# A change to a kernel

A Trainium2 kernel in Tile for eight cores. Each change is traced through the code before it is run; then its result is given, and at the end why.

## The inputs

From the reference program:

~~~python
D_MODEL = 2048
BATCH = 1
SEQ = 256
DEPTH = 2
GRID_W = 64
CTX_LEN = 256
N_MIXERS = 3
HEAD_DIM = 128
N_HEADS = D_MODEL // HEAD_DIM
N_KV_HEADS = 4
GQA_GROUP = N_HEADS // N_KV_HEADS
Q_BLOCK = 128
ROPE_THETA = 10000.0
D_FF = -(-8 * D_MODEL // (3 * 256)) * 256
HYENA_EMB = 33
HYENA_ORDER = 64
HYENA_FAST_DECAY = 0.3
HYENA_SLOW_DECAY = 1.5
HYENA_TARGET = 1e-2
N_MOD = 6
NORM_EPS = 1e-6
F32 = jnp.float32
kernel_name = 'hybrid_hyena_shortconv_gqa_dit_trunk'
_drawn_inputs = setup_float32
def setup_float32(seed: int = 0) -> dict:
    key = jax.random.key(0)
    n_a = len(range(0, DEPTH, N_MIXERS))
    n_b = len(range(1, DEPTH, N_MIXERS))
    n_c = len(range(2, DEPTH, N_MIXERS))
    keys = iter(jax.random.split(key, 40))
    def nrm(shape, scale):
        return jax.random.normal(next(keys), shape, F32) * scale
    d, f = D_MODEL, D_FF
    qkv_cols = (N_HEADS + 2 * N_KV_HEADS) * HEAD_DIM
    return {
        'x': nrm((BATCH, SEQ, d), 1.0),
        'c': nrm((BATCH, d), 1.0),
        'ctx': nrm((BATCH, CTX_LEN, d), 1.0),
        'c_ctx': nrm((d,), 1.0),
        'norm1_g': 1.0 + nrm((DEPTH, d), 0.02),
        'norm2_g': 1.0 + nrm((DEPTH, d), 0.02),
        'w_mod': nrm((DEPTH, d, N_MOD * d), 0.5 * d ** -0.5),
        'b_mod': nrm((DEPTH, N_MOD * d), 0.02),
        'ffn_w_gate': nrm((DEPTH, d, f), d ** -0.5),
        'ffn_w_up': nrm((DEPTH, d, f), d ** -0.5),
        'ffn_w_down': nrm((DEPTH, f, d), f ** -0.5),
        'hy_w_in': nrm((n_a, d, 3 * d), d ** -0.5),
        'hy_b_in': nrm((n_a, 3 * d), 0.02),
        'hy_short_w': nrm((n_a, 3, 3 * d), 3 ** -0.5),
        'hy_short_b': nrm((n_a, 3 * d), 0.02),
        'hy_f_w1': nrm((n_a, HYENA_EMB, HYENA_ORDER), HYENA_EMB ** -0.5),
        'hy_f_b1': nrm((n_a, HYENA_ORDER), 0.1),
        'hy_f_w2': nrm((n_a, HYENA_ORDER, HYENA_ORDER), HYENA_ORDER ** -0.5),
        'hy_f_b2': nrm((n_a, HYENA_ORDER), 0.1),
        'hy_f_w3': nrm((n_a, HYENA_ORDER, HYENA_ORDER), HYENA_ORDER ** -0.5),
        'hy_f_b3': nrm((n_a, HYENA_ORDER), 0.1),
        'hy_f_w4': nrm((n_a, HYENA_ORDER, 2 * d), 0.01),
        'hy_f_freq': 1.0 + nrm((n_a, HYENA_ORDER), 0.02),
        'hy_skip': nrm((n_a, d), 1.0),
        'hy_w_out': nrm((n_a, d, d), d ** -0.5),
        'hy_b_out': nrm((n_a, d), 0.02),
        'sc_w_in': nrm((n_b, d, 3 * d), d ** -0.5),
        'sc_conv_w': nrm((n_b, 3, d), 3 ** -0.5),
        'sc_w_out': nrm((n_b, d, d), d ** -0.5),
        'at_w_qkv': nrm((n_c, d, qkv_cols), d ** -0.5),
        'at_q_g': 1.0 + nrm((n_c, HEAD_DIM), 0.02),
        'at_k_g': 1.0 + nrm((n_c, HEAD_DIM), 0.02),
        'at_w_o': nrm((n_c, d, d), d ** -0.5),
        'final_g': 1.0 + nrm((d,), 0.02),
    }
def setup_float32(seed=0):
    import zlib
    import numpy as np
    out = dict(_drawn_inputs(seed))
    spreads = {}
    factors = {'norm1_g': 2.882,
     'norm2_g': 6.739,
     'hy_b_in': 3.446,
     'hy_short_b': 3.93,
     'hy_f_b1': 3.921,
     'hy_f_b2': 3.534,
     'hy_f_b3': 2.883,
     'hy_f_freq': 8.0,
     'hy_b_out': 45.847,
     'final_g': 8.09}
    for name, (base, spread) in spreads.items():
        noise = np.random.default_rng([zlib.crc32(name.encode()), seed]).standard_normal(out[name].shape)
        drawn = base * np.exp(spread * noise) if base else spread * noise
        out[name] = jnp.asarray(drawn.astype(out[name].dtype))
    for name, factor in factors.items():
        out[name] = (out[name] * factor).astype(out[name].dtype)
    return out
def setup_inputs():
    return {k: jnp.asarray(v).astype(jnp.bfloat16) for k, v in setup_float32(0).items()}
~~~

## The kernel

This version passes the check below. Parts that the changes do not touch are left out, as marked.

~~~python
import math
import ml_dtypes
import numpy as np
import concourse.bass as bass
import concourse.tile as tile
from concourse import mybir
BF = mybir.dt.bfloat16
F32 = mybir.dt.float32
I32 = mybir.dt.int32
ACT = mybir.ActivationFunctionType
ALU = mybir.AluOpType
AX = mybir.AxisListType
ALL = ("core_a", "core_b", "hbm")
D = 2048
T = 256
FS = 704
EPS = 1e-6
GROUP = [list(range(8))]
V_BMOD, V_N1, V_N2, V_BIN, V_SW, V_SB, V_SKIP, V_BOUT, V_SCW, V_FG = (
    0, 12, 14, 16, 19, 28, 31, 32, 33, 36)
NV = 37
def input_shard_spec():
# ... lines 23 to 34 left out
def _consts():
# ... lines 36 to 39 left out
    C = np.cos(ang)
    S = np.sin(ang)
# ... lines 42 to 55 left out
    return dict(fwd=b(fwd), wf=wf, zT=np.ascontiguousarray(z.T), decay=b(decay),
                idb=b(np.eye(128)), idf=np.eye(128, dtype=np.float32))
def chunk(t0, n, pieces=None):
    st = n + 2 + (n % 2)
    pieces = pieces or [(t0, n)]
    return dict(t0=t0, n=n, st=st, pieces=pieces, L=2 * st + 2 * len(pieces))
def kernel(tc, ins, outs):
    nc = tc.nc
    with tc.manual_schedule(engines={mybir.EngineType.PE, mybir.EngineType.SP, mybir.EngineType.Pool}):
        _body(tc, nc, ins, outs[0])
def _body(tc, nc, ins, out):
    v_, s_, t_ = nc.vector, nc.scalar, nc.tensor
    cst = {k: nc.inline_tensor(a, name=f"c_{k}") for k, a in _consts().items()}
    pools = []
    def open_pool(cm):
        pools.append(cm)
        return cm.__enter__()
    one = open_pool(tc.sbuf_pool(name="one", bufs=1))
    wk = open_pool(tc.sbuf_pool(name="wk", bufs=2))
# ... lines 75 to 78 left out
    def bank(shape=None, dt=F32):
        return pm.tile(shape or [128, 512], dt, name="mm", tag="mm")
    def misc(shape=None, dt=F32):
        return px.tile(shape or [128, 512], dt, name="ms", tag="ms")
    wdma, held = [], []
    def load(dst, src, depth=4):
        i = nc.sync.dma_start(out=dst, in_=src)
        if held:
            tc.add_manual_dep(
                i.ins, held.pop().ins.name,
                mybir.DependencyInfo(mybir.DependencyClass.Sync, mybir.DependencyReason.DATA), reason="message first")
        if len(wdma) >= depth:
            tc.add_manual_dep(
# ... lines 92 to 96 left out
    hA = w8p.tile([128, 4096], BF, name="w8", tag="w8")
    hB = w8p.tile([128, 4096], BF, name="w8", tag="w8")
    xtok = w8p.tile([128, 4096], BF, name="w8", tag="w8")[:].rearrange("p (a c) -> p a c", a=2)
    nc.sync.dma_start(out=xtok[:, 0, :], in_=ins["x"][0, 0:128, :])
    pid = nc.sync.partition_id()
    def cols(ap, k):
        return ap[:, bass.ds(pid * 256 + k * D, 256)] if k is not None else ap[:, bass.ds(pid * 256, 256)]
    g_ = nc.gpsimd
    c_row = one.tile([16, 128], BF, name="c_row")
    s_.dma_start(out=c_row[:], in_=ins["c"].rearrange("o (k p) -> (o k) p", p=128))
    idb = one.tile([128, 128], BF, name="idb")
    s_.dma_start(out=idb[:], in_=cst["idb"][:, :])
    vr0 = one.tile([16, 256], BF, name="vr0")
    s_.dma_start(out=vr0[V_N1:V_N1 + 2, :], in_=ins["norm1_g"][:, :])
    s_.dma_start(out=vr0[V_N2:V_N2 + 2, :], in_=ins["norm2_g"][:, :])
    fwd = hA[:, 0:1024].rearrange("p (a f) -> p a f", a=2)
    isn = hA[:, 1024:1536].rearrange("p (a f) -> p a f", a=2)
    wf = one.tile([128, 2], F32, name="wf")
    nc.gpsimd.dma_start(out=wf[:], in_=cst["wf"][:, :])
    x_tm = hB[:, 2048:2560].rearrange("p (a c) -> p a c", a=2)
    vrow = one.tile([NV - 16, 256], BF, name="vrow")
    def slot():
        return w8p.tile([128, 4096], BF, name="w8", tag="w8")
    wm, w_in, w_out, w_gu, w_dn = {}, {}, {}, {}, {}
    def load_cols(store, key, src, k):
        store[key] = v = slot()[:].rearrange("p (kt c) -> p kt c", c=256)
        s2 = src.rearrange("(kt p) c -> p kt c", p=128)
        for h in range(4):
            sl = s2[:, 4 * h:4 * h + 4, :]
            load(v[:, 4 * h:4 * h + 4, :], sl if k is None else sl[:, :, bass.ds(pid * 256 + k * D, 256)])
            yield
    def load_mod(l, k):
        yield from load_cols(wm, (l, k), ins["w_mod"][l], k)
    def load_in(l, k):
        yield from load_cols(w_in, (l, k), ins["hy_w_in" if l == 0 else "sc_w_in"][0], k)
    def load_out(l):
        yield from load_cols(w_out, l, ins["hy_w_out" if l == 0 else "sc_w_out"][0], None)
    def load_gu(l, gi):
        g = ins["ffn_w_gate"][l].rearrange("(kt p) c -> p kt c", p=128)
        u = ins["ffn_w_up"][l].rearrange("(kt p) c -> p kt c", p=128)
        for c0, w, step in (((0, 320, 4), (320, 384, 4))[gi],):
            t = wgp.tile([128, 16, 2 * w], BF, name=f"gu{gi}", tag=f"gu{gi}")
            w_gu[l, gi] = t
            for h in range(0, 16, step):
                hs = slice(h, h + step)
                load(t[:, hs, 0:w], g[:, hs, c0:c0 + w], 3)
                yield
                load(t[:, hs, w:2 * w], u[:, hs, c0:c0 + w], 3)
                yield
    TILE_ROWS = (0, 128, 256, 320, 448, 576)
# ... lines 147 to 198 left out
    KA = hB[:, 0:1024].rearrange("p (a f) -> p a f", a=2)
    KB = hB[:, 1024:2048].rearrange("p (a f) -> p a f", a=2)
# ... lines 201 to 206 left out
    s_.dma_start(out=zT, in_=cst["zT"][:, :])
    fw1 = one.tile([33, 64], BF, name="fw1")
    g_.dma_start(out=fw1[:], in_=ins["hy_f_w1"][0])
    fv_row = one.tile([4, 64], BF, name="fv_row")
    fw23 = one.tile([64, 2, 64], BF, name="fw23")
    for i, nm in enumerate(("hy_f_b1", "hy_f_b2", "hy_f_b3", "hy_f_freq")):
        g_.dma_start(out=fv_row[i:i + 1, :], in_=ins[nm][:, :])
    g_.dma_start(out=fw23[:, 0, :], in_=ins["hy_f_w2"][0])
    g_.dma_start(out=fw23[:, 1, :], in_=ins["hy_f_w3"][0])
    idf = one.tile([128, 128], F32, name="idf")
    def vr(i, n):
        return vrow[i - 16:i - 16 + n, :]
# ... lines 219 to 258 left out
    g_.dma_start(out=vr(V_SKIP, 1), in_=ins["hy_skip"][:, :])
    g_.dma_start(out=vr(V_BOUT, 1), in_=ins["hy_b_out"][:, :])
    g_.dma_start(out=vr(V_SCW, 3), in_=ins["sc_conv_w"][0])
    g_.dma_start(out=vr(V_FG, 1), in_=ins["final_g"].rearrange("(o c) -> o c", o=1))
    pieces = stream()
    def feed(n, hold=None):
        while len(wdma) < n:
            next(pieces)
        if hold is not None:
            held.append(hold)
    feed(10)
    v_.tensor_copy(idf[:], idb[:])
    ones_b = one.tile([128, 1], BF, name="ones_b")
    v_.memset(ones_b[:], 1.0)
    ones_f = one.tile([128, 128], F32, name="ones_f")
    v_.memset(ones_f[:], math.sqrt(D))
    sc = one.tile([128, 16], BF, name="sc")
# ... lines 276 to 278 left out
    xs = one.tile([128, 2, 256], F32, name="xs")
    def own_x():
        for j in range(2):
            p = misc([128, 1024], BF)
            for tt in range(2):
                t_.transpose(p[:, tt * 128:(tt + 1) * 128], x_tm[:, tt, j * 128:(j + 1) * 128], idb[:])
            v_.tensor_copy(xs[:, j, :], p[:, 0:256])
    vc = one.tile([128, 2, NV], F32, name="vc")
    def vcol(idx, j):
        return vc[:, j, idx:idx + 1]
    md = one.tile([128, 2, 12], F32, name="md")
    def mod_mm(l, k):
        w = wm[l, k]
        p = misc()
        for j in range(2):
            for kt in range(16):
                t_.matmul(p[:, j:j + 1], w[:, kt, j * 128:(j + 1) * 128], sc[:, kt:kt + 1],
                          start=kt == 0, stop=kt == 15)
        i = l * 6 + k
        v_.tensor_tensor(md[:, :, i:i + 1], p[:, 0:2].unsqueeze(2), vc[:, :, V_BMOD + i:V_BMOD + i + 1], ALU.add)
    gg = one.tile([128, 2, 4], F32, name="gg")
    def make_g(i, l, k, vbase):
        m = l * 6 + k
        v_.scalar_tensor_tensor(gg[:, :, i:i + 1], md[:, :, m:m + 1], 1.0, vc[:, :, vbase + l:vbase + l + 1],
                                ALU.add, ALU.mult)
    mdc = lambda l, k: [md[:, j, l * 6 + k:l * 6 + k + 1] for j in range(2)]
    ggc = lambda i: [gg[:, j, i:i + 1] for j in range(2)]
    CH_IN = chunk(0, 256, [(0, 128), (128, 128)])
    CH0 = [chunk(0, 129, [(0, 128), (128, 1)]), chunk(129, 127)]
    CH1 = [chunk(0, 128), chunk(128, 128)]
    XL = 272
    buf_a = one.tile([128, 2, 8 * XL], BF, name="buf_a")
    buf_b = one.tile([128, 2, 8 * XL], BF, name="buf_b")
    r_act = [one.tile([128, 8, 774], BF, name=f"ract{c}") for c in range(2)]
    r_in = buf_a[:].rearrange("p c f -> p (c f)")[:, 0:8 * 520].rearrange("p (r f) -> p r f", r=8)
    r_sh = one.tile([128, 8, 6], BF, name="r_sh")
    r_ya = [buf_a[:, c, :].rearrange("p (r f) -> p r f", r=8) for c in range(2)]
    r_yb = [buf_b[:, c, :].rearrange("p (r f) -> p r f", r=8) for c in range(2)]
    r_yl = [r_ya, r_yb]
    r_zl = [r_yb, r_act]
    def gather(cc, i, dst, src):
        inc = cc.remote_dma_broadcast_einops(dst, src, remote_sem=cc.sems[i], repeat="R p f -> S p R f")
        cc.wait_inc(cc.sems[i], inc, acquire=[dst])
    def scatter(cc, i, dst, src):
        inc = cc.remote_dma_broadcast_einops(dst, src, remote_sem=cc.sems[i], rearrange="R p S f -> S p R f")
        cc.wait_inc(cc.sems[i], inc, acquire=[dst])
    def send_x(x, g, sh, ch):
        n, st, t0, L = ch["n"], ch["st"], ch["t0"], ch["L"]
        snd = wk.tile([128, 530], BF, name="snd", tag="snd")
        sq = wk.tile([128, 2, 256], BF, name="sq", tag="sq")
        v_.memset(snd[:, 0:L].rearrange("p (a b) -> p a b", b=2)[:, st:, :], 0.0)
        for j in range(2):
            v_.memset(snd[:, j * st + n:(j + 1) * st], 0.0)
            if sh is not None:
                v_.tensor_copy(snd[:, j * st + n:j * st + n + 1], sh[j])
        for j in range(2):
            s_.activation(sq[:, j, 0:n], x[:, j, t0:t0 + n], ACT.Square)
            v_.tensor_scalar(snd[:, j * st:j * st + n], x[:, j, t0:t0 + n], g[j], None, ALU.mult)
        return snd, sq
    def send_ss(cc, i, dst, snd, sq, ch, hold=None):
        st, t0, L = ch["st"], ch["t0"], ch["L"]
        for q, (a, m) in enumerate(ch["pieces"]):
            p = misc()
            for j in range(2):
                t_.matmul(p[0:m, 0:1], sq[:, j, a - t0:a - t0 + m], ones_b[:], start=j == 0, stop=j == 1)
            o = 2 * st + 2 * q
            last = v_.tensor_copy(snd[0:m, o:o + 2].bitcast(F32), p[0:m, 0:1])
        if hold:
            feed(hold, last)
            feed(hold + 1)
        gather(cc, i, dst[:, :, 0:L].bitcast(F32), snd[:, 0:L].bitcast(F32))
    def rstd(ssv, npc, axis=AX.X):
        rs = wk.tile([128, 2], F32, name="rs", tag="rs")
        v_.tensor_reduce(rs[:, 0:npc], ssv, axis, ALU.add)
        h = wk.tile([128, 2], F32, name="rsh", tag="rsh")
        v_.tensor_scalar(h[:, 0:npc], rs[:, 0:npc], D * EPS, 0.5, ALU.add, ALU.mult)
        y = wk.tile([128, 2], F32, name="rsy", tag="rsy")
        v_.tensor_scalar(y[:, 0:npc].bitcast(I32), h[:, 0:npc].bitcast(I32), -0.5, float(0x5F376908 - (1 << 22)),
                         ALU.mult, ALU.add)
        for cst_ in (1.50087896, 1.50000057):
            for q in range(npc):
                v_.scalar_tensor_tensor(rs[:, q:q + 1], y[:, q:q + 1], h[:, q:q + 1], y[:, q:q + 1], ALU.mult, ALU.mult)
            v_.scalar_tensor_tensor(y[:, 0:npc], rs[:, 0:npc], cst_, y[:, 0:npc], ALU.subtract, ALU.mult)
        return y
    def rstd_prep(dst, ch, ssv=None):
        st, L = ch["st"], ch["L"]
        if ssv is None:
            ssv = dst[:, :, 2 * st:L].bitcast(F32).rearrange("p r i -> p i r")
        y = rstd(ssv, len(ch["pieces"]))
        dgs = []
        for q, (a, m) in enumerate(ch["pieces"]):
            dg = wk.tile([128, 128], F32, name="dg", tag=f"dg{q}")
            v_.tensor_scalar(dg[0:m, 0:m], idf[0:m, 0:m], y[0:m, q:q + 1], None, ALU.mult)
            dgs.append(dg)
        return dgs
    def rstd_rows(dgs, ch):
        n = ch["n"]
        rb = wk.tile([128, 256], F32, name="rb", tag="rb")
        p = misc()
        for q, (a, m) in enumerate(ch["pieces"]):
            o = a - ch["t0"]
            t_.matmul(p[:, o:o + m], ones_f[0:m, :], dgs[q][0:m, 0:m], start=True, stop=True)
        v_.tensor_copy(rb[:, 0:n], p[:, 0:n])
        return rb
    def rhs(dst, ch, kt, extra=0):
        R, j, st = kt // 2, kt % 2, ch["st"]
        return dst[:, R, j * st:j * st + ch["n"] + extra]
    F = {}
    def filt_layer(li):
        if li == 0:
            w1f = one.tile([33, 64], F32, name="w1f")
            v_.tensor_copy(w1f[:], fw1[:])
            w23f = one.tile([64, 2, 64], F32, name="w23f")
            fv = one.tile([64, 4], F32, name="fv")
            p = misc([128, 1024], BF)
            t_.transpose(p[0:64, 0:4], fv_row[:], idb[0:4, 0:4])
            v_.tensor_copy(fv[:], p[0:64, 0:4])
            v_.tensor_scalar(fv[:, 3:4], fv[:, 3:4], 1.0 / (2 * math.pi), None, ALU.mult)
            F.update(w1f=w1f, w23f=w23f, fv=fv, cur=zT)
        fv = F["fv"]
        p = misc()
        lhs = F["w1f"][:] if li == 0 else F["w23f"][:, li - 1, :]
        t_.matmul(p[0:64, 0:256], lhs, F["cur"], start=True, stop=True)
        arg = wk.tile([128, 256], F32, name="arg", tag="t1")[0:64, :]
        v_.tensor_scalar(arg, p[0:64, 0:256], fv[:, li:li + 1], fv[:, 3:4], ALU.add, ALU.mult)
        kk = wk.tile([128, 256], F32, name="kk", tag="ca")[0:64, :]
        v_.tensor_scalar(kk, arg, 12582912.0, None, ALU.add)
        v_.scalar_tensor_tensor(kk, kk, 12582912.0, arg, ALU.subtract, ALU.subtract)
        if li < 2:
            s_.activation(hd[li], kk, ACT.Sin, scale=-6.283185)
            F["cur"] = hd[li]
            if li == 0:
                v_.tensor_copy(F["w23f"][:], fw23[:])
        else:
            F["h"] = one.tile([64, 256], BF, name="h_bf")
            s_.activation(F["h"][:], kk, ACT.Sin, scale=-6.283185)
    def filt_time():
        for tt in range(2):
            p = misc()
            t_.matmul(p[:, 0:512], F["h"][:, tt * 128:(tt + 1) * 128], fw4.rearrange("h b c -> h (b c)"),
                      start=True, stop=True)
            v_.tensor_tensor(kf[:, tt, :], p[:, 0:256], decay[:, tt, :], ALU.mult)
            v_.tensor_tensor(kb[:, tt, :], p[:, 256:512], decay[:, tt, :], ALU.mult)
            if tt == 0:
                nc.gpsimd.memset(kb[0:1, 0, :], 0.0)
            s_.activation(nkb[:, tt, :], kb[:, tt, :], ACT.Copy, scale=-1.0)
    def inv_sines():
        nc.gpsimd.tensor_copy(isn[:, :, :], fwd[:, :, 256:512])
        nc.gpsimd.memset(isn[:, :, 0:1], 0.0)
        nc.gpsimd.memset(isn[0:1, 0, 0:256:2], 1.0)
        nc.gpsimd.memset(isn[0:1, 0, 1:256:2], -1.0)
    def filt_spec(ft):
        p = misc()
        cs, ss = slice(ft * 128, (ft + 1) * 128), slice(256 + ft * 128, 256 + (ft + 1) * 128)
        for o, sl, kk in ((0, cs, kb), (256, ss, nkb)):
            for tt in range(2):
                t_.matmul(p[:, o:o + 256], fwd[:, tt, sl], kf[:, tt, :], start=tt == 0, stop=False)
            for tt in range(2):
                t_.matmul(p[:, o:o + 256], fwd[:, tt, sl], kk[:, tt, :], start=False, stop=tt == 1)
        w = wf[:, ft:ft + 1]
        s_.activation(KA[:, ft, 0:256], p[:, 0:256], ACT.Copy, scale=w)
        s_.activation(KA[:, ft, 256:512], p[:, 0:256], ACT.Copy, scale=w)
        s_.activation(KB[:, ft, 0:256], p[:, 256:512], ACT.Copy, scale=w)
        v_.tensor_scalar(KB[:, ft, 256:512], p[:, 256:512], w, -1.0, ALU.mult, ALU.mult)
        if ft == 0:
            nc.gpsimd.memset(KB[0:1, 0, :], 0.0)
            p = misc()
            for q in range(4):
                t_.matmul(p[0:1, 0:256], fwd[:, q % 2, 256:257], (kf if q < 2 else kb)[:, q % 2, :],
                          start=q == 0, stop=q == 3)
            s_.activation(KA[0:1, 0, 256:512], p[0:1, 0:256], ACT.Copy, scale=wf[0:1, 0:1])
    def in_tile(l, dst, ch, k, j, extra):
        p = bank()
        n = ch["n"]
        for kt in range(16):
            t_.matmul(p[:, 0:n + extra], w_in[l, k][:, kt, j * 128:(j + 1) * 128],
                      rhs(dst, ch, kt, extra), start=kt == 0, stop=kt == 15)
        return p
    H = {}
    def hy_evac(p, k, j, rb):
        bias = wk.tile([128, 2], F32, name="hbias", tag=f"hb{k}")
        v_.tensor_tensor(bias[:, 0:1], p[:, 256:257], vcol(V_BIN + k, j), ALU.add)
        hf = wk.tile([128, 258], BF, name="hf", tag=f"hf{k}")
        v_.tensor_scalar(hf[:, 0:258:257], bias[:, 0:1].to_broadcast([128, 2]), -1.0, None, ALU.mult)
        v_.scalar_tensor_tensor(bias[:, 1:2], bias[:, 0:1], wsum[:, j, k:k + 1], vcol(V_SB + k, j), ALU.mult, ALU.add)
        v_.tensor_tensor(hf[:, 1:257], p[:, 0:256], rb[:], ALU.mult)
        return hf, bias
    def hy_conv(hb, k, j):
        hf, bias = hb
        u = H["u"]
        p = bank()
        for tap in range(3):
            t_.matmul(p[:, 0:256], dconv[:, tap * 3 + k, j, :], hf[:, tap:tap + 256], start=tap == 0, stop=tap == 2)
        if k == 1:
            v_.scalar_tensor_tensor(H["vx"][:, j, :], p[:, 0:256], bias[:, 1:2], u[:, 4 + j, :], ALU.add, ALU.mult)
        else:
            s_.activation(u[:, k * 2 + j, :], p[:, 0:256], ACT.Identity, bias=bias[:, 1:2])
    def hy_T(j):
        pt = misc([128, 1024], BF)
        for tt in range(2):
            t_.transpose(pt[:, tt * 128:(tt + 1) * 128], H["vx"][:, j, tt * 128:(tt + 1) * 128], idb[:])
        s_.activation(H["uT"][:, :, j * 128:(j + 1) * 128],
                      pt[:, 0:256].rearrange("p (a b) -> p a b", b=128), ACT.Copy)
    def hy_F(ft):
        M, uT = H["M"], H["uT"]
        p = bank()
        for tt in range(2):
            t_.matmul(p[:, 0:256], fwd[:, tt, ft * 128:(ft + 1) * 128], uT[:, tt, :], start=tt == 0, stop=tt == 1)
        for tt in range(2):
            t_.matmul(p[:, 256:512], fwd[:, tt, 256 + ft * 128:256 + (ft + 1) * 128], uT[:, tt, :],
                      start=tt == 0, stop=tt == 1)
        v_.tensor_tensor(M[:, ft, 0:2, :].rearrange("p a c -> p (a c)"), p[:], KA[:, ft, :], ALU.mult)
        v_.tensor_tensor(M[:, ft, 2:4, :].rearrange("p a c -> p (a c)"), p[:], KB[:, ft, :], ALU.mult)
    def hy_inv(cc, i, c, ch):
        t0, n = ch["t0"], ch["n"]
        M = H["M"]
        z = wk.tile([128, 260], BF, name="z", tag="z")
        for j in range(2):
            p = bank()
            t_.matmul(p[:, 0:n], dskip[:, j, :], H["vx"][:, j, t0:t0 + n], start=True, stop=False)
            for ft in range(2):
                for q in (0, 3, 1, 2):
                    tr = fwd[:, ft, t0:t0 + n] if q in (0, 3) else isn[:, ft, t0:t0 + n]
                    t_.matmul(p[:, 0:n], M[:, ft, q, j * 128:(j + 1) * 128], tr,
                              start=False, stop=ft == 1 and q == 2)
            zi = v_.tensor_tensor(z[:, j * n:(j + 1) * n], p[:, 0:n], H["u"][:, j, t0:t0 + n], ALU.mult)
        gather(cc, i, r_zl[0][c][:, :, 0:2 * n], z[:, 0:2 * n])
        return zi
    def out_j(l, c, ch, j, g):
        n, t0 = ch["n"], ch["t0"]
        p = bank()
        for kt in range(16):
            R, jj = kt // 2, kt % 2
            t_.matmul(p[:, 0:n], w_out[l][:, kt, j * 128:(j + 1) * 128],
                      r_zl[l][c][:, R, jj * n:(jj + 1) * n], start=kt == 0, stop=kt == 15)
        v_.scalar_tensor_tensor(xs[:, j, t0:t0 + n], p[:, 0:n], g[j], xs[:, j, t0:t0 + n], ALU.mult, ALU.add)
    acts = {}
    def gu_begin(c, n):
        act = wk.tile([128, 774], BF, name="act", tag="act")
        v_.memset(act[0:64, 2 * n:3 * n], 0.0)
        acts[c] = act
    def gu_mm(l, c, ch, i, mid=None):
        n, dst = ch["n"], r_yl[l][c]
        e = 1 if c == 0 else 0
        p = bank()
# ... lines 524 to 528 left out
        for h, q in enumerate(tiles):
            if h and mid:
                mid()
            for kt in range(16):
                t_.matmul(p[:, h * 256:h * 256 + n + e], w[:, kt, q * 128:(q + 1) * 128], rhs(dst, ch, kt, e),
                          start=kt == 0, stop=kt == 15)
        return p
    LO, HI = slice(0, 64), slice(64, 128)
    def gu_out(act, i, sl, t2, bu, sg, n):
        v_.scalar_tensor_tensor(act[sl, i * n:(i + 1) * n], t2[sl, 0:n], bu, sg[sl, 0:n], ALU.add, ALU.mult)
    def ftile(k):
        return wk.tile([128, 130], F32, name=f"f{k}", tag=("f1", "f2", "f3", "si", "sa", "sb2")[k - 1])
    def gu_evac(l, c, ch, i, p, rb, bias):
        n, act = ch["n"], acts[c]
        if c == 0:
            v_.tensor_copy(bias[:, i, :], p[:].rearrange("p (a b) -> p a b", b=256)[:, :, n])
        t1, sg, t2 = ftile(1), ftile(2), ftile(3)
        v_.tensor_tensor(t1[:, 0:n], p[:, 0:n], rb[:, 0:n], ALU.mult)
        s_.activation(sg[:, 0:n], t1[:, 0:n], ACT.Silu, bias=bias[:, i, 0:1])
        v_.tensor_tensor(t2[:, 0:n], p[:, 256:256 + n], rb[:, 0:n], ALU.mult)
        gu_out(act, i, slice(0, 128), t2, bias[:, i, 1:2], sg, n)
    def swap_silu(sg, t1, b, n):
        s_.activation(sg[HI, 0:n], t1[LO, 0:n], ACT.Silu, bias=b[LO])
        s_.activation(sg[LO, 0:n], t1[HI, 0:n], ACT.Silu, bias=b[HI])
    def gu_evac0(l, c, ch, p0, p1, rb, bias):
        n, act = ch["n"], acts[c]
        if c == 0:
            v_.tensor_copy(bias[:, 0, 0:1], p0[:, n:n + 1])
            v_.tensor_copy(bias[LO, 2, 0:1], p0[LO, 256 + n:257 + n])
            v_.tensor_copy(bias[HI, 0, 1:2], p0[HI, 256 + n:257 + n])
            v_.tensor_copy(bias[LO, 0, 1:2], p1[LO, n:n + 1])
            v_.tensor_copy(bias[HI, 1, 1:2], p1[HI, n:n + 1])
            v_.tensor_copy(bias[:, 1, 0:1], p1[:, 256 + n:257 + n])
        t1, sg, t2 = ftile(1), ftile(2), ftile(3)
        v_.tensor_tensor(t1[:, 0:n], p0[:, 0:n], rb[:, 0:n], ALU.mult)
        swap_silu(sg, t1, bias[:, 0, 0:1], n)
        v_.tensor_tensor(t2[HI, 0:n], p0[HI, 256:256 + n], rb[HI, 0:n], ALU.mult)
        v_.tensor_tensor(t2[LO, 0:n], p1[LO, 0:n], rb[LO, 0:n], ALU.mult)
        gu_out(act, 0, slice(0, 128), t2, bias[:, 0, 1:2], sg, n)
        t1h, sgh = ftile(4), ftile(5)
        v_.tensor_tensor(t1h[LO, 0:n], p0[LO, 256:256 + n], rb[LO, 0:n], ALU.mult)
        s_.activation(sgh[HI, 0:n], t1h[LO, 0:n], ACT.Silu, bias=bias[LO, 2, 0:1])
        t1, sg, t2 = ftile(1), ftile(2), ftile(3)
        v_.tensor_tensor(t1[:, 0:n], p1[:, 256:256 + n], rb[:, 0:n], ALU.mult)
        swap_silu(sg, t1, bias[:, 1, 0:1], n)
        v_.tensor_tensor(t2[HI, 0:n], p1[HI, 0:n], rb[HI, 0:n], ALU.mult)
        return sg, sgh, t2
    def gu_evac2(l, c, ch, st, p2, rb, bias):
        n, act = ch["n"], acts[c]
        sg, sgh, t2 = st
        if c == 0:
            v_.tensor_copy(bias[LO, 1, 1:2], p2[LO, n:n + 1])
            v_.tensor_copy(bias[HI, 2, 1:2], p2[HI, n:n + 1])
        v_.tensor_tensor(t2[LO, 0:n], p2[LO, 0:n], rb[LO, 0:n], ALU.mult)
        gu_out(act, 1, slice(0, 128), t2, bias[:, 1, 1:2], sg, n)
        t2h = ftile(6)
        v_.tensor_tensor(t2h[HI, 0:n], p2[HI, 0:n], rb[HI, 0:n], ALU.mult)
        gu_out(act, 2, HI, t2h, bias[HI, 2, 1:2], sgh, n)
    def act_send(cc, i, c, ch, g0, g1):
        n = ch["n"]
        sl = slice(g0 * n, g1 * n)
        gather(cc, i, r_act[c][:, :, sl], acts[c][:, sl])
    def dn_ch(cc, i, c, ch, hooks={}, hold=None):
        n, act = ch["n"], acts[c]
        snd = r_act[c][:, :, 258:258 + 2 * n]
        for R in range(8):
# ... lines 595 to 601 left out
            if R % 2 == 0:
                s_.activation(snd[:, R, :], p[:, 0:2 * n], ACT.Copy)
            else:
                last = v_.tensor_copy(snd[:, R, :], p[:, 0:2 * n])
        if hold:
            feed(hold, last)
            feed(hold + 1)
        scatter(cc, i, r_act[c][:, :, 0:2 * n], snd)
    def sum_ch(c, ch, g):
        n, t0 = ch["n"], ch["t0"]
        p = bank()
        for R in range(8):
            t_.matmul(p[:, 0:2 * n], idb[:], r_act[c][:, R, 0:2 * n], start=R == 0, stop=R == 7)
        for j in range(2):
            v_.scalar_tensor_tensor(xs[:, j, t0:t0 + n], p[:, j * n:(j + 1) * n], g[j], xs[:, j, t0:t0 + n],
                                    ALU.mult, ALU.add)
    def dn_tok(c, ch):
        n = ch["n"]
        p = [bank(), bank()]
        for h, ts in ((0, range(4)), (1, range(4)), (0, (4, 5)), (1, (4, 5))):
            for t in ts:
                for R in range(8):
                    t_.matmul(p[h][:, 0:128], r_act[c][:, R, t * n:(t + 1) * n],
                              w_dn[1][t // 2][:, t % 2 * 8 + R, h * 128:(h + 1) * 128], start=t + R == 0, stop=t + R == 12)
        return p
    def res_tok(cc, i, c, p, xt, g2r, fgr, mid=None):
        t1 = wk.tile([128, 256], F32, name="o1", tag="t1")
        x2 = wk.tile([128, 256], F32, name="o2", tag="ca")
        snd = wk.tile([128, 530], BF, name="snd", tag="snd")
        jk = wk.tile([128, 256], F32, name="jk", tag="rb")
        for h in range(2):
            sl = slice(h * 128, (h + 1) * 128)
            v_.tensor_tensor(t1[:, sl], p[h][:, 0:128], g2r[:, sl], ALU.mult)
            v_.tensor_tensor(x2[:, sl], t1[:, sl], xt[:, c, sl], ALU.add)
            if h and mid:
                mid()
            s_.activation(jk[:, sl], x2[:, sl], ACT.Square, accum_out=snd[:, 256 + 2 * h:258 + 2 * h].bitcast(F32))
            v_.tensor_tensor(snd[:, sl], x2[:, sl], fgr[:, sl], ALU.mult)
        if c == 0:
# ... lines 641 to 644 left out
    def final_prep(c):
        return rstd(r_ya[c][:, :, 256:260].bitcast(F32), 1, AX.XY)
    def final_tok(c, y, h, na):
        o = fo[:, c * 2048:(c + 1) * 2048]
        ov, sv = o.rearrange("p (r f) -> p r f", r=8), r_ya[c][:, :, 0:256]
        lo, hi = 4 * h, 4 * h + 4
        m = hi - na
        if m > lo:
            v_.tensor_scalar(ov[:, lo:m, :], sv[:, lo:m, :], y[:, 0:1], None, ALU.mult)
        if na:
            s_.activation(ov[:, m:hi, :], sv[:, m:hi, :], ACT.Copy, scale=y[:, 0:1])
        eng = nc.scalar if h else nc.sync
        eng.dma_start(out=out[0, c * 128:(c + 1) * 128, lo * 256:hi * 256], in_=o[:, lo * 256:hi * 256])
    def short_evac(p, k, j, c, ch, rb, q, bias, xv):
        n, t0 = ch["n"], ch["t0"]
        b = bias[:, 2 * k + j, :]
        if c == 0:
            v_.tensor_copy(b, p[:, n:n + 1])
        t1 = wk.tile([128, 130], F32, name="si", tag="si")
        v_.tensor_tensor(t1[:, 0:n], p[:, 0:n], rb[:, 0:n], ALU.mult)
        if k == 2:
            s_.activation(xv[:, 0:n], t1[:, 0:n], ACT.Identity, bias=b)
        else:
            v_.scalar_tensor_tensor(q[:, j, 1 + t0:1 + t0 + n], t1[:, 0:n], b, xv[:, 0:n], ALU.add, ALU.mult)
    def short_tap(j, ch, q):
        n, t0 = ch["n"], ch["t0"]
        a = wk.tile([128, 130], F32, name="sa", tag="sa")
        s_.activation(a[:, 0:n], q[:, j, t0:t0 + n], ACT.Copy, scale=vcol(V_SCW, j))
        return a
    def short_conv(a, j, ch, q):
        n, t0 = ch["n"], ch["t0"]
        b = wk.tile([128, 130], F32, name="sb2", tag="sb2")
        v_.scalar_tensor_tensor(b[:, 0:n], q[:, j, t0 + 1:t0 + 1 + n], vcol(V_SCW + 1, j), a[:, 0:n], ALU.mult, ALU.add)
        o = wk.tile([128, 256], F32, name="cv", tag="ca" if j else "t1")
        v_.scalar_tensor_tensor(o[:, 0:n], q[:, j, t0 + 2:t0 + 2 + n], vcol(V_SCW + 2, j), b[:, 0:n], ALU.mult, ALU.add)
        return o
    def short_gate(p, j, c, ch, zch, rb, bias, cv, edge, z):
        n, m = ch["n"], zch["n"]
        b = bias[:, j, :]
        if c == 0:
            v_.tensor_copy(b, p[:, n:n + 1])
        t1 = wk.tile([128, 130], F32, name="si", tag="si")
        v_.tensor_tensor(t1[:, 0:n], p[:, 0:n], rb[:, 0:n], ALU.mult)
        o = c
        v_.scalar_tensor_tensor(z[:, j * m + o:(j + 1) * m], t1[:, 0:m - o], b, cv[:, o:m], ALU.add, ALU.mult)
        if c == 0:
            v_.tensor_scalar(edge[:, j:j + 1], t1[:, m:m + 1], b, None, ALU.add)
        else:
            return v_.tensor_tensor(z[:, j * m:j * m + 1], edge[:, j:j + 1], cv[:, 0:1], ALU.mult)
    def vec_prep():
        for j in range(2):
            p = misc([128, 1024], BF)
            t_.transpose(p[:, 0:NV - 16], vrow[:, j * 128:(j + 1) * 128], idb[0:NV - 16, 0:NV - 16])
            v_.tensor_copy(vc[:, j, 16:NV], p[:, 0:NV - 16])
        v_.tensor_tensor(wsum[:], vc[:, :, V_SW:V_SW + 3], vc[:, :, V_SW + 3:V_SW + 6], ALU.add)
        v_.tensor_tensor(wsum[:], wsum[:], vc[:, :, V_SW + 6:V_SW + 9], ALU.add)
    def diags(k):
        for tap in range(3):
            for j in range(2):
                v_.tensor_scalar(dconv[:, tap * 3 + k, j, :], idb[:], vcol(V_SW + tap * 3 + k, j), None, ALU.mult)
    def warm(k):
        p = misc()
        for _ in range(k):
            t_.matmul(p[:].rearrange("p (a b) -> p a b", a=4), idb[:], idb[:].unsqueeze(1).to_broadcast([128, 4, 128]),
                      start=True, stop=True)
    wsum = one.tile([128, 2, 3], F32, name="wsum")
    dskip = one.tile([128, 2, 128], BF, name="dskip")
    gbo = one.tile([128, 2], F32, name="gbo")
# ... lines 713 to 716 left out
    fb = [one.tile([128, 6, 2], F32, name=f"fb{l}") for l in range(2)]
    with tc.collective(replica_groups=GROUP, sems=6, shared_outs=[buf_a[:], buf_b[:], r_sh[:]]) as cc:
        E = mybir.EngineType
        with tc.manual_schedule(engines={E.PE, E.SP, E.Pool, E.DVE, E.Activation}):
            filt_layer(0)
            for j in range(2):
                p = misc([128, 1024], BF)
                t_.transpose(p[:, 0:16], vr0[:, j * 128:(j + 1) * 128], idb[0:16, 0:16])
                v_.tensor_copy(vc[:, j, 0:16], p[:, 0:16])
            mod_mm(0, 1)
            ssh = wk.tile([128, 6], BF, name="ssh", tag="ssh")
            v_.scalar_tensor_tensor(ssh[:, 0:4].bitcast(F32).unsqueeze(2), md[:, :, 1:2], 1.0,
                                    vc[:, :, V_N1:V_N1 + 1], ALU.add, ALU.mult)
            filt_layer(1)
            mod_mm(0, 0)
            feed(10, v_.tensor_copy(ssh[:, 4:6], md[:, :, 0:1].rearrange("p j o -> p (j o)")))
            feed(22)
            gather(cc, 0, r_sh[:].bitcast(F32), ssh[:].bitcast(F32))
            warm(2)
            filt_layer(2)
            warm(2)
            x4 = r_in[:, :, 0:516].rearrange("p r (j n) -> p r j n", j=2)
            gsv = r_sh[:].bitcast(F32)
            ss_in = wk.tile([128, 2], F32, name="ss_in", tag="ss_in")
            def sq_x(tt):
                s_.activation(hB[:, 0:2048], xtok[:, tt, :], ACT.Square, accum_out=ss_in[:, tt:tt + 1])
            sq_x(0)
            v_.tensor_copy(x4[:, :, :, 256], r_sh[:, :, 4:6])
            for q in range(4):
                p = bank([128, 1024], BF)
                for a in range(4):
                    kt = 4 * q + a
                    for tt in range(2):
                        o = a * 256 + tt * 128
                        t_.transpose(p[:, o:o + 128], xtok[:, tt, kt * 128:(kt + 1) * 128], idb[:])
                for a in range(4):
                    kt = 4 * q + a
                    gk = gsv[:, kt // 2, kt % 2:kt % 2 + 1]
                    if q % 2:
                        s_.activation(x4[:, kt // 2, kt % 2, 0:256], p[:, a * 256:(a + 1) * 256], ACT.Copy, scale=gk)
                    else:
                        v_.tensor_scalar(x4[:, kt // 2, kt % 2, 0:256], p[:, a * 256:(a + 1) * 256], gk, None, ALU.mult)
            v0 = in_tile(0, r_in, CH_IN, 2, 0, 1)
            sq_x(1)
            v1 = in_tile(0, r_in, CH_IN, 2, 1, 1)
            vec_prep()
            dgs = rstd_prep(None, CH_IN, ss_in[:].unsqueeze(2))
            diags(2)
        feed(95)
        filt_time()
        a0 = in_tile(0, r_in, CH_IN, 1, 0, 1)
        a1 = in_tile(0, r_in, CH_IN, 1, 1, 1)
        rb = rstd_rows(dgs, CH_IN)
        v0 = hy_evac(v0, 2, 0, rb)
        v1 = hy_evac(v1, 2, 1, rb)
        a0 = hy_evac(a0, 1, 0, rb)
        diags(1)
        a1 = hy_evac(a1, 1, 1, rb)
        filt_spec(0)
        hy_conv(v0, 2, 0)
        hy_conv(v1, 2, 1)
        own_x()
# ... lines 779 to 782 left out
        for j in range(2):
            v_.tensor_scalar(dskip[:, j, :], idb[:], vcol(V_SKIP, j), None, ALU.mult)
        b0 = hy_evac(in_tile(0, r_in, CH_IN, 0, 0, 1), 0, 0, rb)
        hy_T(0)
        hy_conv(a1, 1, 1)
        b1 = hy_evac(in_tile(0, r_in, CH_IN, 0, 1, 1), 0, 1, rb)
        hy_T(1)
        hy_conv(b0, 0, 0)
# ... lines 791 to 793 left out
        hy_conv(b1, 0, 1)
        warm(2)
        for j in range(2):
            v_.tensor_tensor(gbo[:, j:j + 1], mdc(0, 2)[j], vcol(V_BOUT, j), ALU.mult)
            s_.activation(xs[:, j, :], xs[:, j, :], ACT.Identity, bias=gbo[:, j:j + 1])
        hy_inv(cc, 1, 0, CH0[0])
        hy_inv(cc, 2, 1, CH0[1])
        mod_mm(0, 4)
        make_g(1, 0, 4, V_N2)
        warm(3)
        mod_mm(0, 3)
        warm(2)
        def outs(l, c, ch, g1):
            out_j(l, c, ch, 0, g1)
            out_j(l, c, ch, 1, g1)
        rbk = {}
        def gu_prep(l, CH, c):
            rbk.setdefault(l, ([None, None], [[], []]))[1][c].append(rstd_prep(r_yl[l][c], CH[c]))
            gu_begin(c, CH[c]["n"])
        def gu_phase(l, CH, pairs, mid=None):
            rbs, pend = rbk.setdefault(l, ([None, None], [[], []]))
            for c, i in pairs:
                if i == 0 and not pend[c]:
                    gu_prep(l, CH, c)
                p = gu_mm(l, c, CH[c], i, mid)
                if i == 0:
                    pend[c].append(p)
                    continue
                if i == 1:
                    rbs[c] = rstd_rows(pend[c][0], CH[c])
                    pend[c].append(gu_evac0(l, c, CH[c], pend[c][1], p, rbs[c], fb[l]))
                elif i == 2:
                    gu_evac2(l, c, CH[c], pend[c][2], p, rbs[c], fb[l])
                else:
                    gu_evac(l, c, CH[c], i, p, rbs[c], fb[l])
        outs(0, 0, CH0[0], mdc(0, 2))
        s0 = send_x(xs, ggc(1), mdc(0, 3), CH0[0])
        out_j(0, 1, CH0[1], 0, mdc(0, 2))
        send_ss(cc, 3, r_yl[0][0], *s0, CH0[0])
        out_j(0, 1, CH0[1], 1, mdc(0, 2))
        s1 = send_x(xs, ggc(1), None, CH0[1])
        warm(4)
        send_ss(cc, 4, r_yl[0][1], *s1, CH0[1])
        mod_mm(0, 5)
        warm(1)
        gu_phase(0, CH0, [(0, 0)])
    with tc.collective(replica_groups=GROUP, sems=8, shared_outs=[buf_b[:], r_act[0][:], r_act[1][:]]) as cc:
        gu_phase(0, CH0, [(0, 1), (1, 0), (1, 1), (0, 2), (0, 3), (0, 4), (0, 5), (1, 2)])
        dn_ch(cc, 0, 0, CH0[0])
        gu_phase(0, CH0, [(1, 3), (1, 4), (1, 5)])
        mod_mm(1, 1)
        make_g(2, 1, 1, V_N1)
        mod_mm(1, 0)
        sum_ch(0, CH0[0], mdc(0, 5))
        x0 = send_x(xs, ggc(2), mdc(1, 0), CH0[0])
        ms = tc.manual_schedule(engines={E.PE, E.SP, E.Pool, E.DVE, E.Activation})
        ms.__enter__()
        dn_ch(cc, 1, 1, CH0[1], {1: lambda: send_ss(cc, 2, r_yb[0], *x0, CH0[0])}, 95)
        q = one.tile([128, 768], F32, name="q", tag="uq")[:, 0:516].rearrange("p (j n) -> p j n", j=2)
        v_.memset(q[:, :, 0:1], 0.0)
        v_.memset(q[:, :, 257:258], 0.0)
        edge = one.tile([128, 2], F32, name="edge")
        sbias = one.tile([128, 6, 1], F32, name="sbias")
        def short_in(c, k, j):
            return in_tile(1, r_yb[c], CH0[c], k, j, 1 - c)
        def short_head(c, hook=None):
            dgs = rstd_prep(r_yb[c], CH0[c])
            xv = [wk.tile([128, 130], F32, name="xv", tag="xv") for _ in range(2)]
            p2 = [short_in(c, 2, 0), short_in(c, 2, 1)]
            p1 = [short_in(c, 1, 0)]
            if c == 0:
                rb = rstd_rows(dgs, CH0[c])
                hook()
            p1.append(short_in(c, 1, 1))
            if c == 1:
                rb = rstd_rows(dgs, CH0[c])
            else:
                send_ss(cc, 3, r_yb[1], *x1s[0], CH0[1], 101)
            for k, ps in ((2, p2), (1, p1)):
                for j in range(2):
                    short_evac(ps[j], k, j, c, CH0[c], rb, q, sbias, xv[j])
            return rb
        def short_tail(c, ps, rb, cv, hold=None):
            m = CH1[c]["n"]
            z = wk.tile([128, 260], BF, name="z", tag="z")
            for j in range(2):
                zi = short_gate(ps[j], j, c, CH0[c], CH1[c], rb, sbias, cv[j], edge, z)
            if hold:
                feed(hold, zi)
                feed(hold + 1)
            gather(cc, 4 + c, r_zl[1][c][:, :, 0:2 * m], z[:, 0:2 * m])
        x1s = []
        def sum_b():
            sum_ch(1, CH0[1], mdc(0, 5))
            x1s.append(send_x(xs, ggc(2), None, CH0[1]))
        rb = short_head(0, sum_b)
        cv = [short_conv(short_tap(j, CH1[0], q), j, CH1[0], q) for j in range(2)]
        p0 = [short_in(0, 0, j) for j in range(2)]
        short_tail(0, p0, rb, cv)
        mod_mm(1, 2)
        mod_mm(1, 4)
        make_g(3, 1, 4, V_N2)
        feed(111)
        rb = short_head(1)
        cv = [short_conv(short_tap(j, CH1[1], q), j, CH1[1], q) for j in range(2)]
        mod_mm(1, 3)
        outs(1, 0, CH1[0], mdc(1, 2))
        s0 = send_x(xs, ggc(3), mdc(1, 3), CH1[0])
        p0 = [short_in(1, 0, 0)]
        send_ss(cc, 6, r_yl[1][0], *s0, CH1[0])
        p0.append(short_in(1, 0, 1))
        short_tail(1, p0, rb, cv, 111)
        rows = {}
        def gain_row(r, col):
            row = one.tile([128, 256], F32, name=f"row{r}")
            p = misc()
            for j in range(2):
                dg = wk.tile([128, 128], F32, name="dg", tag=f"dg{j}")
                v_.tensor_scalar(dg[:], idf[:], col[j], None, ALU.mult)
                t_.matmul(p[:, j * 128:(j + 1) * 128], ones_f[:], dg[:], start=True, stop=True)
            v_.tensor_scalar(row[:], p[:, 0:256], 1.0 / math.sqrt(D) if r == 0 else 1.0, None, ALU.mult)
            rows[r] = row
        xt = one.tile([128, 2, 256], F32, name="xt", tag="uq")
        def own_tok(c):
            p = misc()
            for j in range(2):
                t_.transpose(p[:, j * 128:(j + 1) * 128], xs[:, j, c * 128:(c + 1) * 128], idf[:])
            v_.tensor_copy(xt[:, c, :], p[:, 0:256])
        warm(4)
        gain_row(1, [vcol(V_FG, j) for j in range(2)])
        own_tok(0)
        warm(4)
        gu_prep(1, CH1, 0)
        outs(1, 1, CH1[1], mdc(1, 2))
        s1 = send_x(xs, ggc(3), None, CH1[1])
        gu_phase(1, CH1, [(0, 0)], lambda: send_ss(cc, 7, r_yl[1][1], *s1, CH1[1], 116))
        gu_phase(1, CH1, [(0, 1)])
        ms.__exit__(None, None, None)
    with tc.collective(replica_groups=GROUP, sems=7, shared_outs=[buf_a[:], r_act[0][:], r_act[1][:]]) as cc:
        feed(129)
        gu_phase(1, CH1, [(0, 2)])
        act_send(cc, 0, 0, CH1[0], 0, 3)
        feed(136)
        own_tok(1)
        warm(2)
        gu_phase(1, CH1, [(1, 0), (1, 1), (1, 2)])
        act_send(cc, 1, 1, CH1[1], 0, 3)
        gu_phase(1, CH1, [(0, 3), (0, 4), (0, 5)])
        act_send(cc, 2, 0, CH1[0], 3, 6)
        gu_phase(1, CH1, [(1, 3), (1, 4)])
        mod_mm(1, 5)
        gu_phase(1, CH1, [(1, 5)])
        gain_row(0, mdc(1, 5))
        act_send(cc, 3, 1, CH1[1], 3, 6)
        fo = slot()
        v_.memset(fo[:, 0:2], 0.0)
        with tc.manual_schedule(engines={E.PE, E.SP, E.Pool, E.DVE, E.Activation}):
            res_tok(cc, 4, 0, dn_tok(0, CH1[0]), xt, rows[0], rows[1])
            p1 = dn_tok(1, CH1[1])
            y0 = final_prep(0)
            final_tok(0, y0, 0, 4)
            res_tok(cc, 5, 1, p1, xt, rows[0], rows[1])
            final_tok(0, y0, 1, 4)
            y1 = final_prep(1)
# ... lines 958 to 962 left out
~~~

## The check

Each version is built for the chip and then run in the instruction-level simulator with its race detector on. The run must end, and the outputs must be finite and agree with the reference within bounds. A version can fail by a data race, a semaphore race, a deadlock, NaN or inf, wrong values, a read of memory that it has not written, or a refusal by the build. The simulator fills memory that was never written with NaN and refuses most reads of bytes that still belong to an earlier tile. Tile gives a tile its slot at its first write; tiles of one tag take their slots in the order in which the code first writes them, while other ready work may be reordered; a deadlock over slots is found when the kernel is built. The race detector takes semaphore waits and drains, with what follows from them, as order. Queue order serves between TensorE's matmuls and transposes, except in the row-tile case below; on another engine it does not order a compute instruction's write after an earlier compute instruction's read, whatever the distance. It also counts as data races, when nothing orders them, two engines on one PSUM bank and 32-partition quadrant, reads included; two matmuls from different row tiles of one tiling mode into one bank and quadrant; and two Pool instructions in which different Q7 cores both read or both write the same 16 partitions, the cores being counted from each operand's start partition. A wait on an engine's compute instruction covers its earlier compute instructions. Most reads of SBUF or PSUM bytes last written under another tensor's name are refused, padding included.

## Change 1, to the kernel above

~~~diff
--- before.py
+++ after.py
@@ -447,10 +447,12 @@
                 t_.matmul(p[0:1, 0:256], fwd[:, q % 2, 256:257], (kf if q < 2 else kb)[:, q % 2, :],
                           start=q == 0, stop=q == 3)
             s_.activation(KA[0:1, 0, 256:512], p[0:1, 0:256], ACT.Copy, scale=wf[0:1, 0:1])
-    def in_tile(l, dst, ch, k, j, extra):
+    def in_tile(l, dst, ch, k, j, extra, mid=None):
         p = bank()
         n = ch["n"]
         for kt in range(16):
+            if kt == 8 and mid:
+                mid()
             t_.matmul(p[:, 0:n + extra], w_in[l, k][:, kt, j * 128:(j + 1) * 128],
                       rhs(dst, ch, kt, extra), start=kt == 0, stop=kt == 15)
         return p
@@ -666,17 +668,16 @@
             s_.activation(xv[:, 0:n], t1[:, 0:n], ACT.Identity, bias=b)
         else:
             v_.scalar_tensor_tensor(q[:, j, 1 + t0:1 + t0 + n], t1[:, 0:n], b, xv[:, 0:n], ALU.add, ALU.mult)
-    def short_tap(j, ch, q):
+    def short_conv(j, ch, q):
         n, t0 = ch["n"], ch["t0"]
-        a = wk.tile([128, 130], F32, name="sa", tag="sa")
-        s_.activation(a[:, 0:n], q[:, j, t0:t0 + n], ACT.Copy, scale=vcol(V_SCW, j))
-        return a
-    def short_conv(a, j, ch, q):
-        n, t0 = ch["n"], ch["t0"]
-        b = wk.tile([128, 130], F32, name="sb2", tag="sb2")
-        v_.scalar_tensor_tensor(b[:, 0:n], q[:, j, t0 + 1:t0 + 1 + n], vcol(V_SCW + 1, j), a[:, 0:n], ALU.mult, ALU.add)
+        tp = []
+        for k in range(3):
+            a = wk.tile([128, 130], F32, name="tp", tag=("sa", "sb2", "f2")[k])
+            s_.activation(a[:, 0:n], q[:, j, t0 + k:t0 + k + n], ACT.Copy, scale=vcol(V_SCW + k, j))
+            tp.append(a)
         o = wk.tile([128, 256], F32, name="cv", tag="ca" if j else "t1")
-        v_.scalar_tensor_tensor(o[:, 0:n], q[:, j, t0 + 2:t0 + 2 + n], vcol(V_SCW + 2, j), b[:, 0:n], ALU.mult, ALU.add)
+        g_.tensor_tensor(tp[1][:, 0:n], tp[0][:, 0:n], tp[1][:, 0:n], ALU.add)
+        g_.tensor_tensor(o[:, 0:n], tp[1][:, 0:n], tp[2][:, 0:n], ALU.add)
         return o
     def short_gate(p, j, c, ch, zch, rb, bias, cv, edge, z):
         n, m = ch["n"], zch["n"]
@@ -732,9 +733,7 @@
             feed(10, v_.tensor_copy(ssh[:, 4:6], md[:, :, 0:1].rearrange("p j o -> p (j o)")))
             feed(22)
             gather(cc, 0, r_sh[:].bitcast(F32), ssh[:].bitcast(F32))
-            warm(2)
-            filt_layer(2)
-            warm(2)
+            warm(5)
             x4 = r_in[:, :, 0:516].rearrange("p r (j n) -> p r j n", j=2)
             gsv = r_sh[:].bitcast(F32)
             ss_in = wk.tile([128, 2], F32, name="ss_in", tag="ss_in")
@@ -757,6 +756,7 @@
                     else:
                         v_.tensor_scalar(x4[:, kt // 2, kt % 2, 0:256], p[:, a * 256:(a + 1) * 256], gk, None, ALU.mult)
             v0 = in_tile(0, r_in, CH_IN, 2, 0, 1)
+            filt_layer(2)
             sq_x(1)
             v1 = in_tile(0, r_in, CH_IN, 2, 1, 1)
             vec_prep()
@@ -854,21 +854,23 @@
         v_.memset(q[:, :, 257:258], 0.0)
         edge = one.tile([128, 2], F32, name="edge")
         sbias = one.tile([128, 6, 1], F32, name="sbias")
-        def short_in(c, k, j):
-            return in_tile(1, r_yb[c], CH0[c], k, j, 1 - c)
+        def short_in(c, k, j, mid=None):
+            return in_tile(1, r_yb[c], CH0[c], k, j, 1 - c, mid)
         def short_head(c, hook=None):
             dgs = rstd_prep(r_yb[c], CH0[c])
             xv = [wk.tile([128, 130], F32, name="xv", tag="xv") for _ in range(2)]
             p2 = [short_in(c, 2, 0), short_in(c, 2, 1)]
             p1 = [short_in(c, 1, 0)]
+            rb = []
+            rows_ = lambda: rb.append(rstd_rows(dgs, CH0[c]))
             if c == 0:
-                rb = rstd_rows(dgs, CH0[c])
+                rows_()
                 hook()
-            p1.append(short_in(c, 1, 1))
-            if c == 1:
-                rb = rstd_rows(dgs, CH0[c])
+                p1.append(short_in(c, 1, 1))
+                send_ss(cc, 3, r_yb[1], *x1s[0], CH0[1], 101)
             else:
-                send_ss(cc, 3, r_yb[1], *x1s[0], CH0[1], 101)
+                p1.append(short_in(c, 1, 1, rows_))
+            rb = rb[0]
             for k, ps in ((2, p2), (1, p1)):
                 for j in range(2):
                     short_evac(ps[j], k, j, c, CH0[c], rb, q, sbias, xv[j])
@@ -887,22 +889,20 @@
             sum_ch(1, CH0[1], mdc(0, 5))
             x1s.append(send_x(xs, ggc(2), None, CH0[1]))
         rb = short_head(0, sum_b)
-        cv = [short_conv(short_tap(j, CH1[0], q), j, CH1[0], q) for j in range(2)]
+        cv = [short_conv(j, CH1[0], q) for j in range(2)]
         p0 = [short_in(0, 0, j) for j in range(2)]
         short_tail(0, p0, rb, cv)
         mod_mm(1, 2)
         mod_mm(1, 4)
         make_g(3, 1, 4, V_N2)
-        feed(111)
+        feed(113)
         rb = short_head(1)
-        cv = [short_conv(short_tap(j, CH1[1], q), j, CH1[1], q) for j in range(2)]
+        cv = [short_conv(j, CH1[1], q) for j in range(2)]
+        p0 = [short_in(1, 0, j) for j in range(2)]
+        short_tail(1, p0, rb, cv)
         mod_mm(1, 3)
         outs(1, 0, CH1[0], mdc(1, 2))
         s0 = send_x(xs, ggc(3), mdc(1, 3), CH1[0])
-        p0 = [short_in(1, 0, 0)]
-        send_ss(cc, 6, r_yl[1][0], *s0, CH1[0])
-        p0.append(short_in(1, 0, 1))
-        short_tail(1, p0, rb, cv, 111)
         rows = {}
         def gain_row(r, col):
             row = one.tile([128, 256], F32, name=f"row{r}")
@@ -919,14 +919,15 @@
             for j in range(2):
                 t_.transpose(p[:, j * 128:(j + 1) * 128], xs[:, j, c * 128:(c + 1) * 128], idf[:])
             v_.tensor_copy(xt[:, c, :], p[:, 0:256])
-        warm(4)
         gain_row(1, [vcol(V_FG, j) for j in range(2)])
+        warm(1)
+        send_ss(cc, 6, r_yl[1][0], *s0, CH1[0])
         own_tok(0)
         warm(4)
         gu_prep(1, CH1, 0)
         outs(1, 1, CH1[1], mdc(1, 2))
         s1 = send_x(xs, ggc(3), None, CH1[1])
-        gu_phase(1, CH1, [(0, 0)], lambda: send_ss(cc, 7, r_yl[1][1], *s1, CH1[1], 116))
+        gu_phase(1, CH1, [(0, 0)], lambda: send_ss(cc, 7, r_yl[1][1], *s1, CH1[1], 115))
         gu_phase(1, CH1, [(0, 1)])
         ms.__exit__(None, None, None)
     with tc.collective(replica_groups=GROUP, sems=7, shared_outs=[buf_a[:], r_act[0][:], r_act[1][:]]) as cc:
~~~

### Trace

1. The hunks in order.
- `in_tile` gains `mid`, called before kt 8 of 16 while a `bank()` group is open.
- `short_tap` disappears. `short_conv` makes three ACT products in wk tags sa, sb2, f2, and two Pool adds, the second into tag t1 or ca.
- `filt_layer(2)` leaves its place after gather 0, where `warm(5)` now stands.
- `filt_layer(2)` is placed after the first `in_tile` of v0, before `sq_x(1)`.
- `short_in` and `short_head` pass `mid`. For c=1, `rstd_rows` runs inside the fourth `in_tile`. `rb` becomes a list.
- The `short_conv` call sites change; `feed(111)` becomes `feed(113)`; `short_tail(1)` (semaphore 5) moves before `mod_mm(1,3)` and loses its hold; `send_ss` on semaphore 6 leaves.
- `warm(4)` becomes `gain_row(1)`, `warm(1)`, `send_ss` 6. The hold on semaphore 7 goes from 116 to 115.

2. `in_tile` with `mid`. Does a foreign matmul inside an open group spoil the partial sum? At c=1 the group runs kt 0 to 7 with start at kt 0, then `rstd_rows` takes `misc()`, writes it with start=True, and DVE copies it out. Per the Trainium skill's PSUM page a start matmul clears bits over the bank it writes, and per its Tile page two live tiles never share a bank. The misc tile has a tag and pool of its own, so the open group's bits survive and kt 8 to 15 still add. For CH0[1], m is 127 (`ones_f[0:127]`), so the contraction begins at partition 0. Without `mid` the first part of the kernel gets the default None, so those calls are unchanged.

3. The Python name `rb`. The lambda `rows_` closes over the variable `rb`, which is later rebound by `rb = rb[0]`. For c=0 `rows_()` runs before `hook()`; for c=1 it runs at kt 8. Both run before the rebinding, so `rb` has exactly one entry by then. `dgs` is made first by `rstd_prep`. The outer `rows = {}` is a different name. Closed.

4. `short_conv` operands. q is F32, 258 columns per j. c=0: t0=0, n=128, k=0,1,2 read columns 0..127, 1..128, 2..129. Column 0 comes from `v_.memset(q[:, :, 0:1], 0.0)`; columns 1..129 come from `short_evac` with n=129. c=1: t0=128 reads 128..255, 129..256, 130..257; columns 130..256 come from CH0[1] (t0=129, n=127), column 257 from the second memset. Every byte is written under q. Taps V_SCW+0,1,2 are in `vc` from `vec_prep`, filled with index 33..35 of 16..36. The sum q·w0 + q·w1 + q·w2 is the old formula, in F32.

5. Pool adds. `g_` is `nc.gpsimd`, bound near the top. All operands are SBUF F32 [128, 128] starting at partition 0, so the rule that Pool cannot access PSUM is met. The first add writes tp[1] over its own input, at identical addresses. The second reads tp[1] from the same instruction stream. Could different Q7 cores touch the same partitions? Each operand starts at 0, so core k has partitions 16k..16k+15 in both adds. The dependency of the second on the first is a tracked tile access and gets its wait. ACT to Pool and Pool to DVE (`short_gate` reads cv) are likewise tracked.

6. Slots for sa, sb2, f2, with wk bufs=2. At c=0, j=0 takes the first slot of each, j=1 the second. At c=1 the same two return after the Pool adds of c=0 have read them. The two tiles of one tag never need a third live one. Earlier owners are `ftile(2)`, `ftile(5)`, `ftile(6)` of layer 0, all consumed by the end of `gu_phase(0, …, (1,5))`, before this region. Later owners come in `gu_evac0` and `gu_evac2`, after. All tiles are 130 F32 wide, so no tag grows. cv in t1 and ca lives until `short_tail`, and no other t1 or ca tile is written between.

7. `filt_layer(2)` moved. It reads `F["cur"]` = hd[1], written by `filt_layer(1)`, and now runs after `sq_x(0)`, which writes `hB[:, 0:2048]`. Does hd lie there? Its view is among the omitted lines 201 to 206. The printed views leave hB 2560..4095 and hA 1536..4095 free, and KA, KB and x_tm hold the rest of hB. No printed line puts hd under the junk square, so this remains an open point only. The result `h_bf` is read first in `filt_time`, after the block. arg and kk take t1 and ca, free here. p is a misc bank, separate from v0's bank; DVE and ACT both come to this layer in program order after the x4 work, and PE's v0 does not depend on it. No cycle.

8. Order of `short_tail(1)` and `send_ss` 6. Semaphores 5, 6, 7 are each still used by one send and one wait. Can gather 5 land in a peer's `r_act[1]` while that peer still sums it? The sender needs gather 3 from every peer for `short_head(1)`, and each peer sends it after `sum_ch(1)` through xs and `send_x`. Can gather 6 land in `r_yb[0]` too soon? It follows `outs(1,0)`, which needs gather 4 from all, and each gather 4 follows all of that peer's `short_in(0,…)` results. Gather 7 into `r_yb[1]` follows gather 5 in the same way, whose z needs `short_in(1,0,j)`. The chains hold in the new order.

9. Data moved around `send_ss` 6. s0 holds snd and sq; the next tiles of those tags are s1, so two slots suffice. `gain_row(1)` uses misc and dg0, dg1, released by its two matmuls. `own_tok(0)` writes xt in q's tag "uq": q's last readers are the ACT taps of c=1, all earlier in program order. `gu_prep(1, CH1, 0)` still follows gather 6.

10. Feeds. Loads 112 and 113 are now traced earlier, and load 116 instead of 117 waits for the last copy of `send_ss` 7. Before, `gu_mm(1, 0, …, 0)` began with 112 loads traced; now 113, so its first half lacks nothing it had. After `mid` the total is 116 instead of 117; could (0,1) need load 117? Its tiles are of gu0. In `load_gu` g and u pieces alternate, so if the last g is in by 112 the last u is in by 113, unless `stream`, which is left out, interleaves others. `feed(129)` then evens the count. Any slot wait of the tile that 112 and 113 fill holds the SP queue, but the accessors it waits for use earlier loads. `held` gets one entry at 115, popped by load 116; that copy follows only the h=0 matmuls, which need no load past 113. No cycle is visible.

11. Weighing. Neither the Pool adds, the mid-group matmul nor the reordered gathers break an order, and no space is added. The riskiest access is `filt_layer(2)` reading hd[1] after `sq_x(0)`; it is closed only as far as the free ranges of hA and hB in printed lines show, with the feed counts a second, smaller uncertainty. For the gathers, the closing line is `gather(cc, 4 + c, r_zl[1][c][:, :, 0:2 * m], z[:, 0:2 * m])`, whose z needs every earlier read. The forecast is that the version passes.

Verdict before the run: it passes the check (chance of passing: 83 in 100).

### Result

The version passed the check.

## Why change 1 passed

A near version read memory that it had not written, or went out of bounds:

~~~text
concourse.bass_interp.WorkerFailure: Worker process crashed during simulation: 2 (exit code 1), 4 (exit code 1), 5 (exit code 1), 7 (exit code 1), 8 (exit code 1)
Worker 2 raised RuntimeError: Attempt to read data for sbuf tensor gu0_2217 (id: 176) accessed memory that's potentially conflicting with
- gu0_474 (line 138, id: 63)
(The other workers' errors are in this exception's `raised`, and on stderr.)
~~~

From that version to this one:

~~~diff
--- before.py
+++ after.py
@@ -896,5 +896,5 @@
         mod_mm(1, 4)
         make_g(3, 1, 4, V_N2)
-        feed(111)
+        feed(113)
         rb = short_head(1)
         cv = [short_conv(j, CH1[1], q) for j in range(2)]
~~~

The riskiest place is the weight stream, which the change alters by taking the hold off `short_tail(1, p0, rb, cv, 111)`. In the kernel before the change that call ran `feed(hold + 1)`, so 112 loads had been issued before `gu_phase(1, CH1, [(0, 0)], ...)`. `send_ss` 7 feeds more only in `mid`, after the first half (h=0, the 16 matmuls of its first tile) of `gu_mm`.

The near version keeps `feed(111)` but has no hold, so h=0 runs with 111 loads. Its message says a read of `gu0_2217` met bytes of `gu0_474`, two tiles of tag gu0 from `t = wgp.tile(...)`. Part of the new tile had not been written by its load when matmuls read it. The message does not name the reading instruction. It is likely the h=0 matmuls, because `mid` then brings the total to 116, and the missing load is likely the 112th, since 112 sufficed before.

`feed(113)` puts loads 112 and 113 ahead of `short_head(1)` in the code, so the read finds its writer and Tile orders them. The deciding rule, that a read of bytes still belonging to an earlier tile is refused, comes from the check's terms and the message. The exact contents of loads 112 and 113 lie in `stream`, which is left out.

On a chip. No chip run of this version is shown, and a pass in the simulator leaves that open.

The trace in hindsight. The forecast was right. Step 10 decided it: 112 loads before, 113 now, ahead of the first half of `gu_mm`, recounted and correct; it missed only that 111 would have failed. Step 11 ranked the feed count as "a second, smaller uncertainty", below `filt_layer(2)`. Step 7 rested on the left-out lines that place `hd`, and step 10 on the left-out `stream`; the pass settles both doubts for the simulator: `hd` survives `sq_x(0)`, and 113 loads serve the first half.

To carry over. When a change removes or moves a call that also feeds a load stream, recount the loads issued before each tile's first read, and compare with the passing count at that same read.
